# A change to a kernel

A Trainium2 kernel in raw Bass. Each change is traced through the code before it is run; then its result is given, and at the end why.

## The inputs

From the reference program:

~~~python
D_MODEL = 2048
BATCH = 1
SEQ = 256
DEPTH = 1
DEC_BATCH = 8
DEC_SEQ = 4
PAST_LEN = 2048
PAGE_SIZE = 128
HEAD_DIM = 128
MLSTM_HEADS = 8
GDN_HEADS = 8
MLSTM_WIDTH = MLSTM_HEADS * HEAD_DIM
GDN_WIDTH = GDN_HEADS * HEAD_DIM
MIX_WIDTH = MLSTM_WIDTH + GDN_WIDTH
CONV_W = 4
N_META = 16
CHUNK = 64
D_FF = -(-8 * D_MODEL // (3 * 256)) * 256
EPS = 1e-6
IN_SIZES = (MLSTM_WIDTH,) * 4 + (MLSTM_HEADS,) * 2 + (GDN_WIDTH,) * 4 + (GDN_HEADS,) * 2
IN_COLS = sum(IN_SIZES)
kernel_name = "hymba_mlstm_gdn_decode_step"
_drawn_inputs = setup_inputs
def setup_inputs(seed: int = 0) -> dict:
    key = jax.random.key(seed)
    ks = jax.random.split(key, 32)
    f32 = jnp.float32
    nrm = lambda k, shape, s: jax.random.normal(k, shape, f32) * s
    gain = lambda k, shape: 1.0 + 0.05 * jax.random.normal(k, shape, f32)
    dt = jnp.exp(jax.random.uniform(ks[20], (DEPTH, GDN_HEADS), f32, np.log(1e-3), np.log(1e-1)))
    return {
        "x_prompt": nrm(ks[0], (BATCH, SEQ, D_MODEL), 1.0),
        "x_sample": nrm(ks[1], (DEC_BATCH, DEC_SEQ, D_MODEL), 1.0),
        "state_mlstm_C": nrm(ks[2], (DEPTH, DEC_BATCH, MLSTM_HEADS, HEAD_DIM, HEAD_DIM), 0.1),
        "state_mlstm_n": nrm(ks[3], (DEPTH, DEC_BATCH, MLSTM_HEADS, HEAD_DIM), 0.5),
        "state_mlstm_m": 2.0 + nrm(ks[4], (DEPTH, DEC_BATCH, MLSTM_HEADS), 1.0),
        "state_gdn_S": nrm(ks[5], (DEPTH, DEC_BATCH, GDN_HEADS, HEAD_DIM, HEAD_DIM), 0.05),
        "state_gdn_conv": nrm(ks[6], (DEPTH, DEC_BATCH, CONV_W - 1, 3 * GDN_WIDTH), 0.5),
        "meta_tokens": nrm(ks[7], (N_META, D_MODEL), 1.0),
        "norm_pre_mix": gain(ks[8], (DEPTH, D_MODEL)),
        "norm_post_mix": gain(ks[9], (DEPTH, D_MODEL)),
        "norm_pre_ffn": gain(ks[10], (DEPTH, D_MODEL)),
        "norm_post_ffn": gain(ks[11], (DEPTH, D_MODEL)),
        "w_in": nrm(ks[12], (DEPTH, D_MODEL, IN_COLS), D_MODEL ** -0.5),
        "mlstm_b_i": nrm(ks[13], (DEPTH, MLSTM_HEADS), 0.1),
        "mlstm_b_f": 3.0 + nrm(ks[14], (DEPTH, MLSTM_HEADS), 0.5),
        "mlstm_norm": gain(ks[15], (DEPTH, MLSTM_HEADS, HEAD_DIM)),
        "gdn_conv_w": nrm(ks[16], (DEPTH, CONV_W, 3 * GDN_WIDTH), CONV_W ** -0.5),
        "gdn_A_log": jnp.log(jax.random.uniform(ks[17], (DEPTH, GDN_HEADS), f32, 1.0, 16.0)),
        "gdn_dt_bias": jnp.log(jnp.expm1(dt)),
        "gdn_norm": gain(ks[18], (DEPTH, GDN_HEADS, HEAD_DIM)),
        "w_out": nrm(ks[19], (DEPTH, MIX_WIDTH, D_MODEL), MIX_WIDTH ** -0.5),
        "w_gate_up": nrm(ks[21], (DEPTH, D_MODEL, 2 * D_FF), D_MODEL ** -0.5),
        "w_down": nrm(ks[22], (DEPTH, D_FF, D_MODEL), D_FF ** -0.5),
    }
def setup_inputs(seed=0):
    import zlib
    import numpy as np
    out = dict(_drawn_inputs(seed))
    spreads = {}
    factors = {}
    for name, (base, spread) in spreads.items():
        noise = np.random.default_rng([zlib.crc32(name.encode()), seed]).standard_normal(out[name].shape)
        drawn = base * np.exp(spread * noise) if base else spread * noise
        out[name] = __import__('jax').numpy.asarray(drawn.astype(out[name].dtype))
    for name, factor in factors.items():
        out[name] = (out[name] * factor).astype(out[name].dtype)
    return out
~~~

## The kernel

This version passes the check below. Parts that the changes do not touch are left out, as marked.

~~~python
from contextlib import ExitStack
import numpy as np
import concourse.bass as bass
from concourse import mybir
F32 = mybir.dt.float32
F32R = mybir.dt.float32r
U8 = mybir.dt.uint8
ALU = mybir.AluOpType
ACT = mybir.ActivationFunctionType
P = 128
D = 2048
KT = D // P
H = 8
# ... lines 14 to 16 left out
T = NP + NB * DEC
TP = 384
T2 = T - 2 * P
P2 = NP - 2 * P
NG = NB + 1
# ... lines 22 to 26 left out
TAPS = 4
# ... lines 28 to 32 left out
QS = float(P) ** -0.5
NEG = -1e30
EXP_LN_SET = 6
LEVELS = 7
TILE = [(0, 0, P), (1, P, P), (2, 2 * P, T2)]
def constant_tables():
# ... lines 39 to 42 left out
    cols = {}
# ... lines 44 to 56 left out
    at, out = {}, []
    n = 0
    for k, v in cols.items():
        at[k] = (n, n + v.shape[1])
        n += v.shape[1]
        out.append(v)
    joins = []
    for lower in (True, False):
        for lv in range(LEVELS):
# ... lines 66 to 78 left out
_, CONST_AT, _, _ = constant_tables()
CONST_W = max(b for _, b in CONST_AT.values())
class Steps:
    def __init__(self, sem, names):
        self.sem, self.names, self.done = sem, names.split(), 0
        self.n = len(self.names)
    def at(self, it, name):
        return it * self.n + (self.n + self.names.index(name) + 1)
    def before(self, it, name):
        return it * self.n + (self.n + self.names.index(name))
    def prev(self, it, name):
        return it * self.n + (self.names.index(name) + 1)
    def skip(self, eng, it, names):
        eng.wait_ge(self.sem, self.before(it, names[0]))
        eng.sem_inc(self.sem, len(names))
        for name in names:
            self.step(name)
    def step(self, name):
        assert self.names[self.done % self.n] == name, (name, self.names[self.done % self.n])
        self.done += 1
        return self.sem, 1
def build_layer(nc, A, O):
    with ExitStack() as ctx:
# ... lines 102 to 104 left out
        def sem(name):
            return ctx.enter_context(nc.semaphore(name))
# ... lines 107 to 111 left out
        first = ExitStack()
# ... lines 113 to 119 left out
        joins = sb("joins", [P, 2 * LEVELS, T], U8)
        norms = sb("norms", [P, 80])
        eps_c = sb("eps_c", [P, 3])
        sel = sb("sel", [H, P])
        rows_m = sb("rows_m", [H, 2 * T + NB * DEC])
        rows_g = sb("rows_g", [H, 3 * T])
# ... lines 126 to 130 left out
        cols = sb("cols", [P, 3, 6, H])
        def C(name, rows=P):
            a, b = CONST_AT[name]
            return cst[0:rows, a:b]
        ident, ones, mean = C("ident"), C("ones"), C("mean")
# ... lines 136 to 147 left out
        kn = m_("kn", [P, TP])
        qn = m_("qn", [P, T])
        dec = m_("dec", [P, T])
        k_tok = m_("k_tok", [P, 3, P])
        v_tok = m_("v_tok", [P, 3, P])
        fac = m_("fac", [P, T])
        gate = m_("gate", [P, T])
        mixf = m_("mixf", [P, T])
        sq = m_("sq", [P, 2, T])
# ... lines 157 to 160 left out
        cs = g_("cs", [P, 3, TP])
        kb = g_("kb", [P, T])
        qeg = g_("qeg", [P, T])
        decn = g_("decn", [P, T])
        nat = g_("nat", [P, TP])
        pb = g_("pb", [P, TP])
        tinv, uinv = g_("tinv", [P, 3, P]), g_("uinv", [P, 3, P])
        kh_tok = g_("kh_tok", [P, 3, P])
        nkd = g_("nkd", [P, T])
        nkdm = g_("nkdm", [P, NG, T2])
# ... lines 171 to 217 left out
        psum = ctx.enter_context(nc.psum_tensor("psum", [P, 8, 512], F32))
        def B(i, a=0, b=T):
            return psum[:, 2 + i, a:b]
# ... lines 221 to 225 left out
        const_in, small_in, x_in, conv_rows_in = sem("const_in"), sem("small_in"), [sem(f"x_in{t}") for t in range(3)], sem("conv_rows_in")
# ... lines 227 to 235 left out
        tail = Steps(sem("tail"), "c0 c1 c2 c3 c4 c5 n")
        tail_v = Steps(sem("tail_v"), "c0 c1 c2 c3 c4 c5 n")
        y_tok = raw[:, :, 0:12, :].rearrange("p b (t k) n -> p b t k n", t=3)
        U_G, U_M = 4, 4 + 4 * H
        U_O = U_M + 4 * H
# ... lines 241 to 254 stand in the diff
        m_pool = Steps(sem("m_pool"), "sel vm cdec")
        o_pe, o_act = Steps(sem("o_pe"), "ms"), Steps(sem("o_act"), "copy sq")
        f_act, f_dve = Steps(sem("f_act"), "e l s hi"), Steps(sem("f_dve"), "g a u h lo")
        half_done = sem("half_done")
        added = Steps(sem("added"), "0a 0b 1a 1b 2a 2b 3a 3b")
# ... lines 260 to 270 stand in the diff
                      + " " + each("ft"))
        n_pool = Steps(sem("n_pool"), each("x") + " " + each("fx"))
        class Unit:
            def __init__(self, base, it, i, per=4):
                self.u = base + per * it + i
                self.landed = 16 * ((base + i) // 2 - 1) + 8 * per * it
                self.slot = i % 2
# ... lines 278 to 287 left out
        def split_hi(act, w):
            act.wait_ge(raw_in[w.slot], w.landed)
            act.wait_ge(unit_done, w.u - 2)
            act.activation(whi[w.slot][:, :, :], raw[:, w.slot], ACT.Copy).then_inc(hi_done, 1)
        def split_lo(eng, w, done=lo_done):
            eng.wait_ge(hi_done, w.u)
            eng.tensor_tensor(wlo[w.slot][:, :, :], raw[:, w.slot], whi[w.slot][:, :, :].bitcast(F32),
                              ALU.subtract).then_inc(done, 1)
# ... lines 296 to 303 left out
        PARTS = 8
        def unit_part(pe, w, part, xh, xl, split=lo_pool):
            if part == 0:
                pe.wait_ge(split, w.u)
                pe.wait_ge(evac_done, w.u - 2)
            n = KT // PARTS
            ins = products(pe, psum[:, w.slot, 0:T], tiles(w, range(part * n, part * n + n), xh, xl),
# ... lines 311 to 319 stand in the diff
        def conv_groups(t):
            t = t[:, DEC0:DEC0 + (NB - 1) * GW + DEC]
            return bass.AP(t.tensor, t.offset, [list(t.ap[0]), [GW, NB], [1, DEC]])
        def stage_dst(i, kind):
            if i == 3:
# ... lines 325 to 341 left out
        def _(sp):
            xp, xs, meta = A["x_prompt"][0], A["x_sample"].rearrange("b t d -> (b t) d"), A["meta_tokens"]
            sp.dma_start(xtok[0:META, 0, :], meta).then_inc(x_in[0], 16)
            sp.dma_start(xtok[META:P, 0, :], xp[0:P - META, :]).then_inc(x_in[0], 16)
            sp.dma_start(xtok[:, 1, :], xp[P - META:2 * P - META, :]).then_inc(x_in[1], 16)
            sp.dma_start(xtok[0:P2, 2, :], xp[2 * P - META:SEQ, :]).then_inc(x_in[2], 16)
            sp.dma_start(xtok[P2:T2, 2, :], xs).then_inc(x_in[2], 16)
            sp.dma_start(raw[:, 1, :, 0:2 * H], w_in_v[:, :, 4 * W1:4 * W1 + 2 * H]).then_inc(gates_in, 16)
            sp.dma_start(raw[:, 1, :, 2 * H:4 * H], w_in_v[:, :, IN_COLS - 2 * H:IN_COLS]).then_inc(gates_in, 16)
# ... lines 351 to 391 left out
        def _(pool):
            for c in (a_pool, g_pool, m_pool, n_pool):
                pool.sem_inc(c.sem, c.n)
            pool.sem_inc(lo_pool, U_G + 3)
            def pads(h):
                pool.wait_ge(const_in, 16)
# ... lines 398 to 400 left out
            for n, part in enumerate((stage[:, :, 0:TAPS - 1], kn[:, T:TP])):
                pool.memset(part, 0.0).then_inc(*a_pool.step(f"z{n}"))
# ... lines 403 to 405 left out
            pool.memset(col_src[:, :, :], 0.0).then_inc(*a_pool.step("z2"))
            pool.dma_start(scan_m[:, :, :], A["scan_mask"]).then_inc(st_stored, 16)
            pool.wait_ge(joins_in, 16)
            pool.tensor_copy(joins[:, :, :], join_masks[:, :, :]).then_inc(*a_pool.step("joins"))
            pool.wait_ge(a_dve.sem, a_dve.at(0, "ci1"))
            pads(0)
            pool.wait_ge(a_dve.sem, a_dve.at(0, "cols"))
            pool.wait_ge(a_act.sem, a_act.at(0, "kh"))
            for n, part in enumerate((cs[:, :, T:TP], nat[:, T:TP], pb[:, T:TP])):
                pool.memset(part, 0.0).then_inc(*a_pool.step(f"z{3 + n}"))
# ... lines 416 to 425 left out
            def store_state(s_view, p_view, h):
                pool.dma_start(of(s_view, h), st_out[:, 0:NB, :]).then_inc(st_stored, 16)
                pool.dma_start(of(p_view, h), st_out[:, NB:NG, :]).then_inc(st_stored, 16)
            load_state(S_v, 0)
# ... lines 430 to 450 stand in the diff
                pool.tensor_tensor(st_out[:, 0:NB, :], st_in[:, :, :],
                                   dcs[:, 2:2 + NB].unsqueeze(2).to_broadcast([P, NB, P]), ALU.mult
                                   ).then_inc(*g_pool.step("sdec"))
                pool.wait_ge(evac_done, Unit(U_G, it, 2).u)
                pool.wait_ge(const_in, 16)
                pool.tensor_copy(conv_out[:, :, bass.ds(it, 1), 3 * NB:].rearrange("p c o r -> p (c o) r"),
                                 stage[:, :, DEC0 - 3:DEC0]).then_inc(*g_pool.step("save_p"))
                pool.wait_ge(const_in, 16)
# ... lines 459 to 464 stand in the diff
                pool.tensor_tensor(vm[:, :, :], wv[0:T2, 2, :].unsqueeze(1).to_broadcast([T2, NG, P]),
                                   C("gmask", T2).unsqueeze(2).to_broadcast([T2, NG, P]), ALU.mult
                                   ).then_inc(*g_pool.step("wm"))
                split_lo(pool, nxt[4], lo_pool)
                pool.wait_ge(g_pe.sem, g_pe.at(it, "o"))
                pool.wait_ge(g_pool.sem, g_pool.at(it, "sdec"))
                load_state(C_v, 0) if last else load_state(S_v, it + 1)
                pool.wait_ge(g_dve.sem, g_dve.at(it, "sp"))
                store_state(SO_s, SO_p, it)
# ... lines 474 to 476 left out
            pool.wait_ge(g_dve.sem, g_dve.at(H - 1, "mixlo"))
            pool.memset(vpad[:, T:TP], 0.0).then_inc(pads_ready, 1)
            def mlstm(it, last):
                split = (lambda i: None) if last else (lambda i: split_lo(pool, Unit(U_M, it, 4 + i), lo_pool))
                pool.wait_ge(m_pe.sem, m_pe.before(it, "bc"))
                pool.wait_ge(const_in, 16)
                pool.tensor_copy(sel[:, :], ident[0:H, bass.ds(it, 1)].to_broadcast([H, P])).then_inc(*m_pool.step("sel"))
                split(1)
                pool.wait_ge(m_act.sem, m_act.at(it, "v"))
                pool.wait_ge(m_pe.sem, m_pe.before(it, "bc"))
# ... lines 487 to 515 left out
            pool.wait_ge(m_act.sem, m_act.at(H - 1, "mixhi"))
            pool.wait_ge(m_dve.sem, m_dve.at(H - 1, "mixlo"))
# ... lines 518 to 537 left out
        def _(act):
# ... lines 539 to 562 left out
            w0 = [Unit(U_G, 0, i) for i in range(5)]
            act.wait_ge(a_dve.sem, a_dve.at(0, "ones"))
# ... lines 565 to 587 left out
            act.wait_ge(a_pool.sem, a_pool.at(0, "z0"))
# ... lines 589 to 613 left out
            s0 = lambda name, out, in_, fn, need=(), **kw: a(name, out, in_, fn, need, **kw)
# ... lines 615 to 617 left out
            def gdn(it, kind):
                early = kind == "g"
                nxt = [Unit(U_G, it, 4 + i) for i in range(5)]
                def taken(i):
                    if i < 3:
                        act.wait_ge(g_dve.sem, g_dve.prev(it, f"c{i}w3"))
                        act.wait_ge(g_pool.sem, g_pool.at(it, "save_d"))
                    else:
                        act.wait_ge(g_dve.sem, g_dve.at(it, "gate"))
                    evacuate(act, nxt[i], i, kind)
                go = to_unit(lambda i: split_hi(act, nxt[i]), taken)
                def s(name, out, in_, fn, need=(), slot=None, **kw):
                    if slot:
                        go(SLOT_G[slot])
                    for c, x in need:
# ... lines 633 to 646 stand in the diff
                def next_sigmoid(c):
                    if early:
                        sigmoid(s, g_dve, c)
                    else:
                        g_act.skip(act, it, [f"e{c}{x}" for x in "pdls"])
                for lv in range(1, LEVELS):
                    s(f"p{lv}", pb[:, 0:T], B(1), ACT.Copy, [(g_pe, f"p{lv}")], f"p{lv}")
                    if lv in (3, 6):
                        next_sigmoid(lv // 3 - 1)
# ... lines 656 to 669 stand in the diff
                gdn(it, "g")
            gdn(H - 1, "m")
            def mlstm(it, last):
                own = Unit(U_M, it, 3)
                nxt = [Unit(U_M, it, 4 + i) for i in range(5)]
# ... lines 675 to 678 left out
                def s(name, out, in_, fn, need=(), slot=None, **kw):
                    if slot:
                        go(SLOT_M[slot])
                    for c, x in need:
                        act.wait_ge(c.sem, c.at(it, x))
                    act.wait_ge(m_act.sem, m_act.before(it, name))
                    act.activation(out, in_, fn, **kw).then_inc(*m_act.step(name))
                go(0)
                act.wait_ge(evac_done, own.u)
                act.wait_ge(m_dve.sem, m_dve.before(it, "o1"))
                act.wait_ge(m_pe.sem, m_pe.before(it, "bc"))
# ... lines 690 to 693 left out
                act.wait_ge(m_pool.sem, m_pool.before(it, "sel"))
# ... lines 695 to 707 left out
            act.wait_ge(m_dve.sem, m_dve.at(H - 1, "mixlo"))
            with act.Fori(0, KT // 4) as it:
                for i in range(4):
# ... lines 711 to 713 left out
                    act.wait_ge(o_pe.sem, o_pe.before(m, "ms"))
                    act.wait_ge(o_act.sem, o_act.before(m, "copy"))
# ... lines 716 to 718 left out
                    act.activation(fsq[:, 0, :], psum[:, w.slot, 0:T], ACT.Square).then_inc(*o_act.step("sq"))
                    act.wait_ge(o_act.sem, o_act.at(m, "sq"))
                    act.sem_inc(evac_done, 1)
            def n(name, out, in_, fn, need=(), **kw):
                for c, x in need:
                    act.wait_ge(c.sem, c.at(0, x))
                act.wait_ge(n_act.sem, n_act.before(0, name))
                act.activation(out, in_, fn, **kw).then_inc(*n_act.step(name))
            split_hi(act, Unit(U_F, 0, 1))
            act.wait_ge(o_pe.sem, o_pe.at(KT - 1, "ms"))
            n("ln", frb[:, :], psum[:, 2, 0:T], ACT.Ln, scale=1.0 / KT, bias=eps_c[:, 0:1])
            n("r", frb[:, :], frb[:, :], ACT.Exp, scale=-0.5)
# ... lines 731 to 736 stand in the diff
                for j in range(4):
                    q = 4 * group + j
                    g, u = (Unit(base, it, i0 + 2 * j + x, per) for x in range(2))
                    if not (first and j == 0):
                        split_hi(act, u)
                    act.wait_ge(f_dve.sem, f_dve.at(q, "g"))
                    act.wait_ge(f_act.sem, f_act.before(q, "e"))
                    act.activation(fs[:, :], fe[:, :], ACT.Exp, scale=-1.0).then_inc(*f_act.step("e"))
                    act.wait_ge(f_act.sem, f_act.before(q, "l"))
# ... lines 746 to 752 stand in the diff
            def down(base, it, i0, per=24, last=False):
                for n_ in range(3 if last else 4):
                    split_hi(act, Unit(base, it, i0 + n_ + 1, per))
            gate_up(0, 0, U_F, 0, 0, first=True)
            with act.Fori(0, FG // 2) as it:
# ... lines 758 to 774 left out
        def _(pe):
# ... lines 776 to 778 left out
            def wait(it, *need):
                for c, x in need:
                    pe.wait_ge(c.sem, c.at(it, x))
            def mm(out, a, b, start=True, stop=True):
                return pe.matmul(out, a, b, start=start, stop=stop, skip_group_check=True)
            pe.wait_ge(const_in, 16)
# ... lines 785 to 792 left out
            for k in range(KT + 4):
                if k < KT:
                    if k >= 4:
                        wait(0, (a_act, f"xo{k - 4}"))
                    for t, s0, n in TILE:
                        ins = pe.transpose(psum[:, 2 + k % 4, s0:s0 + n], xtok[0:n, t, k * P:k * P + P], ident[0:n, 0:n])
                    ins.then_inc(*a_pe.step(f"x{k}"))
                if k == CONV_AT:
                    pe.wait_ge(rows_in, 16 * 8)
                    wait(0, (a_act, "ss2"))
# ... lines 803 to 805 left out
                    ins.then_inc(*a_pe.step("conv"))
                if k >= 4:
                    if k == 4:
                        pe.wait_ge(lo_done, U_G)
                        wait(0, (a_dve, "rb"), (a_dve, "n_in"))
                    wait(0, (a_dve, f"ul{k - 4}"))
# ... lines 812 to 817 left out
            wait(0, (a_act, "gates"))
            for q in range(4):
                ins = mm(psum[0:H, 2 + q, 0:T], ident[0:4 * H, q * H:q * H + H], gates[:, :])
            ins.then_inc(*a_pe.step("sel"))
# ... lines 822 to 824 left out
            wait(0, (a_dve, "bc"), (a_act, "kh"), (a_act, "wl"))
            for t in range(3):
                for q in range(6):
                    c0 = (t * 6 + q) * H
                    ins = mm(psum[:, 2, c0:c0 + H], col_src[:, q, t * P:t * P + P], ident[0:H, 0:H],
                             start=(t == 0 and q == 0), stop=(t == 2 and q == 5))
# ... lines 831 to 836 stand in the diff
                    while todo and (todo[0][0] <= slot or slot == 4 * PARTS):
# ... lines 838 to 863 stand in the diff
                        ins = pe.transpose(B(0, t * P, t * P + P), kn[:, t * P:t * P + P], ident)
                    ins.then_inc(*g_pe.step("tr"))
                def l0():
                    wait(it, (g_dve, "nat"), (g_pool, "ui"))
                    for t, s0, n in TILE:
                        ins = mm(B(2, s0, s0 + n), nat[:, t * P:t * P + P], ident[:, 0:n], t == 0, t == 2)
# ... lines 870 to 876 stand in the diff
                    return go
                def q(lv):
                    def go():
                        wait(it, (g_act, f"p{lv}"), (g_dve, f"u{lv - 1}"))
# ... lines 881 to 884 left out
                        ins.then_inc(*g_pe.step(f"q{lv}"))
                    return go
                def nkd_():
                    wait(it, (g_dve, f"u{LEVELS - 1}"), (g_dve, "qkd"), (g_dve, "kb2"))
                    for t, s0, n in TILE:
                        ins = mm(B(4, s0, s0 + n), k_tok[:, t, :], uinv[:, t, 0:n], t == 0, t == 2)
                    ins.then_inc(*g_pe.step("nkd"))
                def w0():
                    wait(it, (g_act, "vb2"))
                    mm(B(5, 0, P), uinv[:, 0, :], v_tok[:, 0, :]).then_inc(*g_pe.step("w0"))
                def s1():
                    wait(it, (g_act, "w0"), (g_dve, "kh2"))
                    mm(B(0, 0, P), kh_tok[:, 0, :], wv[:, 0, :]).then_inc(*g_pe.step("s1"))
                def w1():
                    wait(it, (g_dve, "s1"), (g_act, "nkd"))
                    mm(B(5, P, 2 * P), uinv[:, 1, :], v_tok[:, 1, :], True, False)
                    mm(B(5, P, 2 * P), nkd[:, P:2 * P], s_chunk[:, 0, :], False, True).then_inc(*g_pe.step("w1"))
                def s2():
                    wait(it, (g_act, "w1"))
                    mm(B(0, P, 2 * P), kh_tok[:, 1, :], wv[:, 1, :]).then_inc(*g_pe.step("s2"))
                def w2():
                    wait(it, (g_dve, "s2"), (g_dve, "nkdm"))
# ... lines 907 to 911 left out
                    mm(out, nkdm[:, NB, :], s_chunk[:, 1, :], False, True).then_inc(*g_pe.step("w2"))
                def o():
                    wait(it, (g_act, "w2"), (g_dve, "qeg"))
# ... lines 915 to 921 left out
                    ins.then_inc(*g_pe.step("o"))
                def st():
                    wait(it, (g_pool, "wm"), (g_dve, f"t{LEVELS - 1}"))
                    for bank, g0, gn in ((1, 0, 4), (2, 4, 4), (3, 8, 1)):
                        ins = mm(B(bank, 0, gn * P), kh_tok[0:T2, 2, :], vm[:, g0:g0 + gn, :])
# ... lines 927 to 940 stand in the diff
                    pe.wait_ge(pads_ready, H + 1)
                    for t in range(3):
                        pe.transpose(B(3, t * P, t * P + P), kn[:, t * P:t * P + P], ident)
                    for t in range(3):
                        ins = pe.transpose(B(4, t * P, t * P + P), vpad[:, t * P:t * P + P], ident)
                    ins.then_inc(*m_pe.step("tr"))
                def bc():
                    wait(it, (m_pool, "sel"))
                    pe.wait_ge(m_dve.sem, m_dve.before(it, "o1"))
                    mm(B(0, 0, T + NB * DEC), sel[:, :], rows_m[:, 0:T + NB * DEC])
                    mm(B(1), sel[:, :], rows_m[:, T + NB * DEC:]).then_inc(*m_pe.step("bc"))
                def sc():
                    wait(it, (m_act, "k"))
# ... lines 954 to 959 left out
                def num():
                    wait(it, (m_dve, "pm"), (m_act, "v"), (m_dve, "qi"))
# ... lines 962 to 967 left out
                def den():
                    wait(it, (m_dve, "nq"))
                    over_keys(2, lambda t: ones)
                    mm(B(2, NP, T), ones, nq[:, :], False, True).then_inc(*m_pe.step("den"))
                def st():
                    wait(it, (m_dve, "kw2"), (m_pool, "vm"), (m_dve, "dmax"))
# ... lines 974 to 981 left out
                def ms():
# ... lines 983 to 988 left out
            pe.wait_ge(m_dve.sem, m_dve.at(H - 1, "mixlo"))
# ... lines 990 to 999 left out
            pe.wait_ge(m_dve.sem, m_dve.at(H - 1, "mixlo"))
            def sum_squares(m):
                wait(m, (o_act, "sq"))
                first = isinstance(m, int) and m == 0
# ... lines 1004 to 1068 left out
        def _(dve):
# ... lines 1070 to 1073 left out
                def s(name, op, *args, need=(), **kw):
                    for c, x in need:
                        dve.wait_ge(c.sem, c.at(it, x))
                    dve.wait_ge(own.sem, own.before(it, name))
                    if op == dve.copy_predicated:
                        dve.sem_inc(join_turn, 1)
                    op(*args, **kw).then_inc(*own.step(name))
                return s
            copy, tt, ts, stt = dve.tensor_copy, dve.tensor_tensor, dve.tensor_scalar, dve.scalar_tensor_tensor
# ... lines 1083 to 1112 left out
            bias = lambda n: bias8[:, n:n + 1]
# ... lines 1114 to 1127 left out
            dve.wait_ge(a_pool.sem, a_pool.at(0, "z2"))
# ... lines 1129 to 1150 left out
            flat3 = lambda x: x[:, :, :].rearrange("p t n -> p (t n)")
# ... lines 1152 to 1158 left out
            def silu(s, ac):
                s("cs_p", tt, cs[:, :, 0:NP], cs[:, :, 0:NP], y[:, :, 0:NP], ALU.mult, need=[(ac, "e2s")])
                for c in range(3):
                    args = group_cols(cs[:, c, :]), group_cols(cs[:, c, :]), conv_groups(y[:, c, :]), ALU.mult
                    if c < 2:
                        dve.tensor_tensor(*args)
                    else:
                        s("cs_d", tt, *args)
            dve.wait_ge(pads_ready, 1)
            for c in range(3):
                dve.wait_ge(evac_done, Unit(U_G, 0, c).u)
                convolve(a, c, 0, range(TAPS))
            dve.wait_ge(a_pool.sem, a_pool.at(0, "z5"))
            silu(a, a_act)
            def gdn(it, last):
                nxt = [Unit(U_G, it, 4 + i) for i in range(3)]
                s = runner(g_dve, it)
                def next_conv(c, taps):
                    if last:
                        g_dve.skip(dve, it, [f"c{c}w{i}" for i in taps])
                        return
                    if taps[0] == 0:
# ... lines 1181 to 1227 stand in the diff
                s("mixlo", tt, mix_lo[:, bass.ds(it + H, 1), :].rearrange("p o t -> p (o t)"), mixf[:, :],
                  mix_hi[:, bass.ds(it + H, 1), :].rearrange("p o t -> p (o t)").bitcast(F32), ALU.subtract, need=[(g_act, "mixhi")])
            with dve.Fori(0, H - 1) as it:
                gdn(it, False)
            gdn(H - 1, True)
# ... lines 1233 to 1272 left out
            dve.sem_inc(lo_done, U_O - U_G - 3)
# ... lines 1274 to 1285 left out
                if k >= 2:
                    s(f"ul{k - 2}", stt, u_lo[:, k - 2, :], x2[:, k - 2, :], weight(2, k - 2), u_hi[:, k - 2, :].bitcast(F32),
                      ALU.mult, ALU.subtract, need=[(n_act, f"uh{k - 2}")])
            def gate_up(group, parity, base, it, i0, per=24, first=False):
                for j in range(4):
# ... lines 1291 to 1303 stand in the diff
                    s("h", tt, fh[:, :], fh[:, :], fe[:, :], ALU.mult)
                    s("lo", tt, h_lo[:, parity, j, :], fh[:, :], h_hi[:, parity, j, :].bitcast(F32), ALU.subtract,
                      need=[(f_act, "hi")])
            def down(group, base, it, i0, per=24, last=False):
                for n in range(4):
                    if not (last and n == 3):
                        split_lo(dve, Unit(base, it, i0 + n + 1, per))
                    for m, half in ((0, "a"), (2, "b")):
                        if half == "a":
                            dve.wait_ge(half_done, 4 * group + (n + 1))
                        else:
                            dve.wait_ge(unit_done, Unit(base, it, i0 + n, per).u)
                        dve.wait_ge(acc_zero, 1)
                        dve.wait_ge(added.sem, added.before(group, f"{n}{half}"))
                        dve.tensor_tensor(acc_s[:, 4 * n + m:4 * n + m + 2, :], acc_s[:, 4 * n + m:4 * n + m + 2, :],
                                          psum[:, 4 + m:6 + m, 0:T], ALU.add).then_inc(*added.step(f"{n}{half}"))
# ... lines 1320 to 1338 left out
def kernel(**inputs):
# ... lines 1340 to 1342 left out
    table, _, joins, scan_mask = constant_tables()
# ... lines 1344 to 1351 left out
~~~

## The check

Each version is built for the chip and then run in the instruction-level simulator with its race detector on. The run must end, and the outputs must be finite and agree with the reference within bounds. A version can fail by a data race, a semaphore race, a deadlock, NaN or inf, wrong values, a read of memory that it has not written, or a refusal by the build. The simulator fills memory that was never written with NaN and refuses most reads of bytes that still belong to an earlier tile. The race detector takes semaphore waits and drains, with what follows from them, as order. Queue order serves between TensorE's matmuls and transposes, except in the row-tile case below; on another engine it does not order a compute instruction's write after an earlier compute instruction's read, whatever the distance. It also counts as data races, when nothing orders them, two engines on one PSUM bank and 32-partition quadrant, reads included; two matmuls from different row tiles of one tiling mode into one bank and quadrant; and two Pool instructions in which different Q7 cores both read or both write the same 16 partitions, the cores being counted from each operand's start partition. A wait on an engine's compute instruction covers its earlier compute instructions. Most reads of SBUF or PSUM bytes last written under another tensor's name are refused, padding included.

## Change 1, to the kernel above

~~~diff
--- before.py
+++ after.py
@@ -241,14 +241,14 @@
         U_F = U_O + KT
         U_END = U_F + 12 * FG
         SPLIT_AT, CONV_AT = 3, 8
-        g_pe = Steps(sem("g_pe"), "bc ss kk tr l0 " + " ".join(f"p{i} q{i}" for i in range(1, LEVELS))
-                     + " nkd w0 s1 w1 s2 w2 o st ms")
-        g_act = Steps(sem("g_act"), "ln rs dec_exp vb0 vb1 vb2 z0 z1 z2 p1 p2 p3 e0p e0d e0l e0s p4 p5 p6 e1p e1d e1l e1s"
-                      + " nkd w0 w1 w2 osq e2p e2d e2l e2s oln ors esq mixhi")
-        g_dve = Steps(sem("g_dve"), "qn kn kb qeg d1 d2 d3 e0 e1 e2 qkd nat kb0 kb1 kb2 kh0 kh1 kh2 gate "
-                      + "t0 u0 t1 u1 c0w0 c0w1 t2 u2 c0w2 c0w3 t3 u3 t4 u4 c1w0 c1w1 t5 u5 c1w2 c1w3 t6 u6"
-                      + " nkdm s1 s2 c2w0 c2w1 c2w2 c2w3 so0 so1 sp cs_p cs_d omul omix mixlo")
-        g_pool = Steps(sem("g_pool"), "sel decn ti ui sdec save_p save_d wm")
+        g_pe = Steps(sem("g_pe"), "ss kk tr l0 " + " ".join(f"p{i} q{i}" for i in range(1, LEVELS))
+                     + " nkd w0 s1 w1 s2 w2 o st ms bc")
+        g_act = Steps(sem("g_act"), "dec_exp ln rs vb0 vb1 vb2 z0 z1 z2 p1 p2 p3 e0p e0d e0l e0s p4 p5 p6 e1p e1d e1l e1s"
+                      + " nkd w0 w1 w2 e2p e2d e2l e2s osq esq oln ors mixhi")
+        g_dve = Steps(sem("g_dve"), "e0 e1 e2 kn kb qn qeg d1 d2 d3 nat t0 u0 qkd kb0 kb1 kb2 t1 u1 kh0 kh1 kh2 gate"
+                      + " t2 u2 c0w0 c0w1 t3 u3 c0w2 c0w3 t4 u4 c1w0 c1w1 t5 u5 c1w2 c1w3 t6 u6"
+                      + " nkdm s1 c2w0 c2w1 s2 c2w2 c2w3 cs_p cs_d so0 so1 sp omul omix mixlo")
+        g_pool = Steps(sem("g_pool"), "decn ti ui sdec save_p save_d sel wm")
         m_pe = Steps(sem("m_pe"), "bc tr sc num den st ms")
         m_act = Steps(sem("m_act"), "q k vp oe v exp absd hsq ln rs mixhi")
         m_dve = Steps(sem("m_dve"), "o1 gate e0 e1 e2 kw0 kw1 kw2 pm qi nq dcp dmax drec h nm na np co0 co1 cp fg mixf mixlo")
@@ -260,11 +260,11 @@
         each = lambda *names: " ".join(f"{x}{k}" for k in range(KT) for x in names)
         skew = lambda early, late: " ".join([f"{early}{k}" for k in range(1)] + [x for k in range(1, KT) for x in
                                             (f"{early}{k}", f"{late}{k - 1}")] + [f"{late}{KT - 1}"])
-        a_pe = Steps(sem("a_pe"), "norms rb " + " ".join(f"x{k}" + (" conv" if k == CONV_AT else "") for k in range(KT)) + " sel cols")
+        a_pe = Steps(sem("a_pe"), "norms rb " + " ".join(f"x{k}" + (" conv" if k == CONV_AT else "") for k in range(KT)) + " sel cols bc")
         a_act = Steps(sem("a_act"), "ss0 ss1 ss2 ln r " + skew("xo", "uh") + " gates ea bexp abs aexp aln iexp em eg wl kh " + " ".join(f"e{c}{x}" for c in range(3) for x in "pdls") + " esq")
         a_dve = Steps(sem("a_dve"), "ones norms convw n_in dg0 dg1 dg2 rb " + skew("ut", "ul") + " ci0 ci1"
                       + " li yf0 yf1 b1 b2 lf sp lg bsc gsc c mx0 t8 mx1 ng0 ng1 msc r it wl0 wl1 ngg kh0 kh1 kh2 kh3 nb bc cols " + " ".join(f"c{c}w{i}" for c in range(3) for i in range(TAPS)) + " cs_p cs_d")
-        a_pool = Steps(sem("a_pool"), "z0 z1 z2 joins z3 z4 z5")
+        a_pool = Steps(sem("a_pool"), "z0 z1 z2 joins z3 z4 z5 sel")
         n_pe = Steps(sem("n_pe"), "ms2 ffn " + each("y"))
         n_act = Steps(sem("n_act"), "ln r " + each("sq", "uh") + " ln2 r2 " + each("fq") + " ln3 r3 " + each("yc"))
         n_dve = Steps(sem("n_dve"), " ".join((f"t{k} " if k < KT else "") + (f"ul{k - 2}" if k >= 2 else "") for k in range(KT + 2))
@@ -311,9 +311,9 @@
                            first=(part == 0), last=(part == PARTS - 1))
             if part == PARTS - 1:
                 ins.then_inc(unit_done, 1)
-        SLOT_G = dict(bc=0, ss=1)
-        for n, name in enumerate(g_pe.names[2:]):
-            SLOT_G[name] = min(4 * PARTS, 6 + n + (n > 21))
+        SLOT_G = dict(ss=0, kk=5, tr=6, l0=7, nkd=20, w0=21, s1=22, w1=23, s2=24, w2=25, o=27, st=28, ms=30, bc=31)
+        for n in range(1, LEVELS):
+            SLOT_G[f"p{n}"], SLOT_G[f"q{n}"] = 6 + 2 * n, 7 + 2 * n
         SLOT_M = dict(bc=1, tr=3, sc=5, num=11, den=13, st=16, ms=22)
         def group_cols(t, a=NP, w=DEC):
             return t[:, a:a + NB * w].rearrange("p (b w) -> p b w", w=w)
@@ -430,21 +430,23 @@
             pool.wait_ge(a_dve.sem, a_dve.at(0, "c2w3"))
             pool.wait_ge(m_out, 32)
             split_lo(pool, Unit(U_G, 0, 4), lo_pool)
+            def select(head, counter, step):
+                pool.wait_ge(const_in, 16)
+                pool.tensor_copy(sel[:, :], ident[0:H, bass.ds(head, 1)].to_broadcast([H, P])).then_inc(*counter.step(step))
+            select(0, a_pool, "sel")
             def gdn(it, last):
                 nxt = [Unit(U_G, it, 4 + i) for i in range(5)]
-                pool.wait_ge(g_pe.sem, g_pe.before(it, "bc"))
-                pool.wait_ge(const_in, 16)
-                pool.tensor_copy(sel[:, :], ident[0:H, bass.ds(it, 1)].to_broadcast([H, P])).then_inc(*g_pool.step("sel"))
+                pool.wait_ge(g_act.sem, g_act.at(it, "dec_exp"))
+                pool.wait_ge(g_dve.sem, g_dve.before(it, "e0"))
+                pool.tensor_tensor(decn[:, :], dec[:, :], C("neg_strict"), ALU.mult).then_inc(*g_pool.step("decn"))
+                pool.wait_ge(g_pe.sem, g_pe.prev(it, "bc"))
+                for name, buf in (("ti", tinv), ("ui", uinv)):
+                    pool.tensor_tensor(buf[:, :, :], ident.unsqueeze(1).to_broadcast([P, 3, P]),
+                                       ident.unsqueeze(1).to_broadcast([P, 3, P]), ALU.mult).then_inc(*g_pool.step(name))
                 if not last:
                     pool.wait_ge(g_dve.sem, g_dve.prev(it, "c2w3"))
                     pads(it + 1)
                 split_lo(pool, nxt[1], lo_pool)
-                pool.wait_ge(g_act.sem, g_act.at(it, "dec_exp"))
-                pool.wait_ge(g_dve.sem, g_dve.before(it, "qn"))
-                pool.tensor_tensor(decn[:, :], dec[:, :], C("neg_strict"), ALU.mult).then_inc(*g_pool.step("decn"))
-                for name, buf in (("ti", tinv), ("ui", uinv)):
-                    pool.tensor_tensor(buf[:, :, :], ident.unsqueeze(1).to_broadcast([P, 3, P]),
-                                       ident.unsqueeze(1).to_broadcast([P, 3, P]), ALU.mult).then_inc(*g_pool.step(name))
                 pool.wait_ge(st_loaded, 16 * (it + 1))
                 pool.wait_ge(g_dve.sem, g_dve.at(it, "d3"))
                 pool.wait_ge(st_stored, 32 * it + 16)
@@ -459,6 +461,10 @@
                 pool.tensor_copy(conv_out[:, :, bass.ds(it, 1), 0:3 * NB].rearrange("p c o (b r) -> p (c o) b r", r=3),
                                  stage[:, :, DEC0:XW].rearrange("p c (b w) -> p c b w", w=GW)[:, :, :, GW - 3:GW]
                                  ).then_inc(*g_pool.step("save_d"))
+                if last:
+                    g_pool.skip(pool, it, ["sel"])
+                else:
+                    select(it + 1, g_pool, "sel")
                 split_lo(pool, nxt[2], lo_pool)
                 split_lo(pool, nxt[3], lo_pool)
                 pool.wait_ge(g_act.sem, g_act.at(it, "w2"))
@@ -633,14 +639,13 @@
                         act.wait_ge(c.sem, c.at(it, x))
                     act.wait_ge(g_act.sem, g_act.before(it, name))
                     act.activation(out, in_, fn, **kw).then_inc(*g_act.step(name))
+                s("dec_exp", dec[:, :], dec[:, :], ACT.Exp, [(g_dve, "e2")])
+                s("ln", sq[:, :, :], psum[:, 5:8:2, 0:T], ACT.Ln, [(g_pe, "ss")], bias=eps_c[:, 0:1])
+                s("rs", sq[:, :, :], sq[:, :, :], ACT.Exp, scale=-0.5)
                 go(0)
-                s("ln", sq[:, :, :], psum[:, 5:7, 0:T], ACT.Ln, [(g_pe, "ss")], "ss", bias=eps_c[:, 0:1])
-                s("rs", sq[:, :, :], sq[:, :, :], ACT.Exp, scale=-0.5)
-                s("dec_exp", dec[:, :], dec[:, :], ACT.Exp, [(g_dve, "e2")], "bc")
                 for t in range(3):
                     s(f"vb{t}", v_tok[:, t, :], B(5, t * P, t * P + P), ACT.Copy, [(g_pe, "tr")], "tr",
                       scale=cols[:, t, 4, bass.ds(it, 1)])
-                act.wait_ge(g_dve.sem, g_dve.before(it, "qn"))
                 s("z0", gate[:, :], stage_z[:, :], ACT.Exp, scale=-1.0)
                 s("z1", gate[:, :], gate[:, :], ACT.Ln, bias=eps_c[:, 1:2])
                 s("z2", gate[:, :], gate[:, :], ACT.Exp, scale=-1.0)
@@ -656,14 +661,14 @@
                 s("nkd", nkd[:, :], B(4), ACT.Copy, [(g_pe, "nkd")], "nkd")
                 for t in range(3):
                     s(f"w{t}", wv[:, t, :], B(5, t * P, t * P + P), ACT.Copy, [(g_pe, f"w{t}")], f"w{t}")
-                s("osq", sq[:, 0, :], B(4), ACT.Square, [(g_pe, "o")], "o")
                 next_sigmoid(2)
-                s("oln", fac[:, :], B(5), ACT.Ln, [(g_pe, "ms")], "ms", bias=eps_c[:, 0:1])
-                s("ors", fac[:, :], fac[:, :], ACT.Exp, scale=-0.5)
+                s("osq", fac[:, :], B(4), ACT.Square, [(g_pe, "o")], "o")
                 if early:
                     s("esq", sq[:, :, :], cs[:, 0:2, 0:T], ACT.Square, [(g_dve, "cs_d")])
                 else:
                     g_act.skip(act, it, ["esq"])
+                s("oln", fac[:, :], B(5), ACT.Ln, [(g_pe, "ms")], "ms", bias=eps_c[:, 0:1])
+                s("ors", fac[:, :], fac[:, :], ACT.Exp, scale=-0.5)
                 go(4 * PARTS)
                 s("mixhi", mix_hi[:, bass.ds(it + H, 1), :].rearrange("p o t -> p (o t)"), mixf[:, :], ACT.Copy, [(g_dve, "omix")])
             with act.Fori(0, H - 1) as it:
@@ -731,6 +736,7 @@
             for k in range(KT):
                 n(f"sq{k}", fs16[:, k, :], x2[:, k, :], ACT.Square, [(n_pool, f"x{k}")])
                 n(f"uh{k}", u_hi[:, k, :], x2[:, k, :], ACT.Copy, scale=norms[:, 2 * KT + k:2 * KT + k + 1])
+            split_hi(act, Unit(U_F, 0, 2))
             n("ln2", frb[:, :], psum[:, 4, 0:T], ACT.Ln, [(n_pe, "ms2")], scale=1.0 / KT, bias=eps_c[:, 0:1])
             n("r2", frb[:, :], frb[:, :], ACT.Exp, scale=-0.5)
             def gate_up(group, parity, base, it, i0, per=24, first=False):
@@ -746,7 +752,8 @@
                     act.activation(fs[:, :], fs[:, :], ACT.Ln, bias=eps_c[:, 1:2]).then_inc(*f_act.step("l"))
                     act.wait_ge(f_act.sem, f_act.before(q, "s"))
                     act.activation(fs[:, :], fs[:, :], ACT.Exp, scale=-1.0).then_inc(*f_act.step("s"))
-                    split_hi(act, Unit(base, it, i0 + 2 * j + 2, per))
+                    if not (first and j == 0):
+                        split_hi(act, Unit(base, it, i0 + 2 * j + 2, per))
                     act.wait_ge(f_dve.sem, f_dve.at(q, "h"))
                     act.wait_ge(f_act.sem, f_act.before(q, "hi"))
                     act.activation(h_hi[:, parity, j, :], fh[:, :], ACT.Copy).then_inc(*f_act.step("hi"))
@@ -831,6 +838,10 @@
             ins.then_inc(*a_pe.step("cols"))
             for part in range(PARTS):
                 unit_part(pe, Unit(U_G, 0, 3), part, u_hi, u_lo, lo_done)
+            def broadcast():
+                for row in range(3):
+                    ins = mm(B(row), sel[:, :], rows_g[:, row * T:row * T + T])
+                return ins
             def interleave(steps, slots, unit):
                 todo = [(slots[name], name, fn) for name, fn in steps]
                 for slot in range(4 * PARTS + 1):
@@ -838,26 +849,21 @@
                         todo.pop(0)[2]()
                     if slot < 4 * PARTS and unit is not None:
                         unit_part(pe, unit(slot // PARTS), slot % PARTS, u_hi, u_lo)
-            def gdn(it):
-                def bc():
-                    wait(it, (g_pool, "sel"))
-                    pe.wait_ge(g_dve.sem, g_dve.before(it, "qn"))
-                    for q, (bank, row) in enumerate(((0, 0), (1, 1), (2, 2))):
-                        ins = mm(B(bank), sel[:, :], rows_g[:, row * T:row * T + T])
-                    ins.then_inc(*g_pe.step("bc"))
+            def gdn(it, last):
                 def ss():
-                    pe.wait_ge(g_act.sem, g_act.prev(it, "esq"))
+                    for c, x in ((g_act, "esq"), (g_act, "oln"), (g_dve, "sp")):
+                        pe.wait_ge(c.sem, c.prev(it, x))
                     mm(B(3), ones, sq[:, 0, :])
-                    mm(B(4), ones, sq[:, 1, :]).then_inc(*g_pe.step("ss"))
+                    mm(B(5), ones, sq[:, 1, :]).then_inc(*g_pe.step("ss"))
                 def kk():
-                    wait(it, (g_act, "ln"), (g_dve, "kb"))
+                    wait(it, (g_act, "ln"), (g_dve, "qn"))
                     for t, s0, n in TILE:
                         mm(B(3, s0, s0 + n), kn[:, t * P:t * P + P], kb[:, s0:s0 + n], t == 0, t == 2)
                     for t, s0, n in TILE:
                         ins = mm(B(4, s0, s0 + n), kn[:, t * P:t * P + P], qn[:, s0:s0 + n], t == 0, t == 2)
                     ins.then_inc(*g_pe.step("kk"))
                 def tr():
-                    wait(it, (g_dve, "e2"))
+                    wait(it, (g_dve, "kn"))
                     for t in range(3):
                         pe.transpose(B(5, t * P, t * P + P), cs[:, 2, t * P:t * P + P], ident)
                     for t in range(3):
@@ -870,7 +876,7 @@
                     ins.then_inc(*g_pe.step("l0"))
                 def p(lv):
                     def go():
-                        wait(it, (g_dve, f"t{lv - 1}"), (g_dve, "kb"))
+                        wait(it, (g_dve, f"t{lv - 1}"))
                         for t, s0, n in TILE:
                             ins = mm(B(1, s0, s0 + n), nat[:, t * P:t * P + P], tinv[:, t, 0:n], t == 0, t == 2)
                         ins.then_inc(*g_pe.step(f"p{lv}"))
@@ -927,14 +933,22 @@
                     ins.then_inc(*g_pe.step("st"))
                 def ms():
                     wait(it, (g_act, "osq"))
-                    mm(B(5), mean, sq[:, 0, :]).then_inc(*g_pe.step("ms"))
-                return [("bc", bc), ("ss", ss), ("kk", kk), ("tr", tr), ("l0", l0)] \
+                    mm(B(5), mean, fac[:, :]).then_inc(*g_pe.step("ms"))
+                def bc():
+                    if last:
+                        g_pe.skip(pe, it, ["bc"])
+                    else:
+                        wait(it, (g_pool, "sel"), (g_dve, "so1"))
+                        broadcast().then_inc(*g_pe.step("bc"))
+                return [("ss", ss), ("kk", kk), ("tr", tr), ("l0", l0)] \
                     + [x for lv in range(1, LEVELS) for x in ((f"p{lv}", p(lv)), (f"q{lv}", q(lv)))] \
-                    + [("nkd", nkd_), ("w0", w0), ("s1", s1), ("w1", w1), ("s2", s2), ("w2", w2), ("o", o), ("st", st), ("ms", ms)]
+                    + [("nkd", nkd_), ("w0", w0), ("s1", s1), ("w1", w1), ("s2", s2), ("w2", w2), ("o", o), ("st", st), ("ms", ms), ("bc", bc)]
             wait(0, (a_act, "esq"))
+            pe.wait_ge(a_pool.sem, a_pool.at(0, "sel"))
+            broadcast().then_inc(*a_pe.step("bc"))
             with pe.Fori(0, H - 1) as it:
-                interleave(gdn(it), SLOT_G, lambda i: Unit(U_G, it, 4 + i))
-            interleave(gdn(H - 1), SLOT_G, lambda i: Unit(U_G, H - 1, 4 + i))
+                interleave(gdn(it, False), SLOT_G, lambda i: Unit(U_G, it, 4 + i))
+            interleave(gdn(H - 1, True), SLOT_G, lambda i: Unit(U_G, H - 1, 4 + i))
             def mlstm(it):
                 def tr():
                     wait(it, (m_act, "vp"))
@@ -1181,47 +1195,52 @@
                         dve.wait_ge(evac_done, nxt[c].u)
                         dve.wait_ge(pads_ready, it + 2)
                     convolve(s, c, it + 1, taps)
-                s("qn", stt, qn[:, :], cs[:, 0, 0:T], QS, sq[:, 0, :], ALU.mult, ALU.mult, need=[(g_act, "rs")])
-                s("kn", tt, kn[:, 0:T], cs[:, 1, 0:T], sq[:, 1, :], ALU.mult)
-                s("kb", tt, kb[:, :], kn[:, 0:T], B(1), ALU.mult, need=[(g_pe, "bc")])
+                dve.wait_ge(g_pe.sem, g_pe.prev(it, "bc"))
+                for t, s0, n in TILE:
+                    s(f"e{t}", stt, dec[:, s0:s0 + n], B(0, s0, s0 + n), cols[:, t, 2, bass.ds(it, 1)],
+                      C("cap_g")[:, s0:s0 + n], ALU.add, ALU.min)
+                s("kn", tt, kn[:, 0:T], cs[:, 1, 0:T], sq[:, 1, :], ALU.mult, need=[(g_act, "rs")])
+                s("kb", tt, kb[:, :], kn[:, 0:T], B(1), ALU.mult)
+                s("qn", stt, qn[:, :], cs[:, 0, 0:T], QS, sq[:, 0, :], ALU.mult, ALU.mult)
                 s("qeg", tt, qeg[:, :], qn[:, :], B(2), ALU.mult)
                 s("d1", copy, dcs[:, 0:1], B(2, 2 * P - 1, 2 * P))
                 s("d2", copy, dcs[:, 1:2], B(2, NP - 1, NP))
                 s("d3", copy, dcs[:, 2:2 + NB], group_cols(B(2))[:, :, DEC - 1])
-                for t, s0, n in TILE:
-                    s(f"e{t}", stt, dec[:, s0:s0 + n], B(0, s0, s0 + n), cols[:, t, 2, bass.ds(it, 1)],
-                      C("cap_g")[:, s0:s0 + n], ALU.add, ALU.min)
-                s("qkd", tt, dec[:, :], dec[:, :], B(4), ALU.mult, need=[(g_pe, "kk"), (g_pool, "decn")])
-                s("nat", tt, nat[:, 0:T], decn[:, :], B(3), ALU.mult)
+                s("nat", tt, nat[:, 0:T], decn[:, :], B(3), ALU.mult, need=[(g_pe, "kk"), (g_pool, "decn")])
+                def join(lv):
+                    mask = lambda n: joins[:, n, :]
+                    t_src, u_src, by = (B(2), nat[:, 0:T], "l0") if lv == 0 else (B(2), B(3), f"q{lv}")
+                    s(f"t{lv}", dve.copy_predicated, flat3(tinv)[:, 0:T], mask(lv), t_src, need=[(g_pe, by), (g_pool, "ui")])
+                    s(f"u{lv}", dve.copy_predicated, flat3(uinv)[:, 0:T], mask(LEVELS + lv), u_src)
+                join(0)
+                s("qkd", tt, dec[:, :], dec[:, :], B(4), ALU.mult)
                 for t in range(3):
                     s(f"kb{t}", ts, k_tok[:, t, :], B(0, t * P, t * P + P), cols[:, t, 3, bass.ds(it, 1)], None, ALU.mult,
                       need=[(g_pe, "tr")])
+                join(1)
                 for t in range(3):
                     s(f"kh{t}", ts, kh_tok[:, t, :], B(0, t * P, t * P + P), cols[:, t, 5, bass.ds(it, 1)], None, ALU.mult)
                 s("gate", tt, gate[:, :], gate[:, :], stage_z[:, :], ALU.mult, need=[(g_act, "z2")])
-                join = lambda n: joins[:, n, :]
-                s("t0", dve.copy_predicated, flat3(tinv)[:, 0:T], join(0), B(2), need=[(g_pe, "l0"), (g_pool, "ti")])
-                s("u0", dve.copy_predicated, flat3(uinv)[:, 0:T], join(LEVELS), nat[:, 0:T], need=[(g_pool, "ui")])
-                for lv in range(1, LEVELS):
-                    if lv in (2, 3, 5, 6):
-                        next_conv(lv // 4, (0, 1) if lv in (2, 5) else (2, 3))
-                    s(f"t{lv}", dve.copy_predicated, flat3(tinv)[:, 0:T], join(lv), B(2), need=[(g_pe, f"q{lv}")])
-                    s(f"u{lv}", dve.copy_predicated, flat3(uinv)[:, 0:T], join(LEVELS + lv), B(3))
+                join(2)
+                for lv in range(3, LEVELS):
+                    next_conv((lv - 3) // 2, (0, 1) if lv % 2 else (2, 3))
+                    join(lv)
                 s("nkdm", tt, nkdm[:, :, :], nkd[:, 2 * P:T].unsqueeze(1).to_broadcast([P, NG, T2]),
                   C("gmask_rows").rearrange("p (g t) -> p g t", g=NG), ALU.mult, need=[(g_act, "nkd")])
                 s("s1", copy, s_chunk[:, 0, :], B(0, 0, P), need=[(g_pe, "s1")])
+                next_conv(2, (0, 1))
                 s("s2", stt, s_chunk[:, 1, :], s_chunk[:, 0, :], dcs[:, 0:1], B(0, P, 2 * P), ALU.mult, ALU.add,
                   need=[(g_pe, "s2")])
-                next_conv(2, range(TAPS))
+                next_conv(2, (2, 3))
+                if last:
+                    g_dve.skip(dve, it, ["cs_p", "cs_d"])
+                else:
+                    silu(s, g_act)
                 for n in range(2):
                     s(f"so{n}", tt, st_out[:, 4 * n:4 * n + 4, :], st_out[:, 4 * n:4 * n + 4, :],
                       B(1 + n, 0, 512).rearrange("p (g e) -> p g e", g=4), ALU.add, need=[(g_pe, "st"), (g_pool, "sdec")])
                 dve.wait_ge(st_stored, 32 * it + 16)
                 s("sp", stt, st_out[:, NB, :], s_chunk[:, 1, :], dcs[:, 1:2], B(3, 0, P), ALU.mult, ALU.add)
-                if last:
-                    g_dve.skip(dve, it, ["cs_p", "cs_d"])
-                else:
-                    silu(s, g_act)
                 s("omul", stt, mixf[:, :], B(4), norms[:, bass.ds(72 + it, 1)], fac[:, :], ALU.mult, ALU.mult,
                   need=[(g_act, "ors")])
                 s("omix", tt, mixf[:, :], mixf[:, :], gate[:, :], ALU.mult)
@@ -1291,13 +1310,15 @@
                     q = 4 * group + j
                     bank = 2 * (j % 2)
                     if first and j == 0:
+                        split_lo(dve, Unit(U_F, 0, 2))
                         dve.wait_ge(n_act.sem, n_act.at(0, "r2"))
                     else:
                         split_lo(dve, Unit(base, it, i0 + 2 * j + 1, per))
                     s = runner(f_dve, q)
                     dve.wait_ge(unit_done, Unit(base, it, i0 + 2 * j, per).u)
                     s("g", tt, fe[:, :], psum[:, bank, 0:T], frb[:, :], ALU.mult)
-                    split_lo(dve, Unit(base, it, i0 + 2 * j + 2, per))
+                    if not (first and j == 0):
+                        split_lo(dve, Unit(base, it, i0 + 2 * j + 2, per))
                     s("a", tt, fe[:, :], fe[:, :], fs[:, :], ALU.mult, need=[(f_act, "s")])
                     dve.wait_ge(unit_done, Unit(base, it, i0 + 2 * j + 1, per).u)
                     s("u", tt, fh[:, :], psum[:, bank + 1, 0:T], frb[:, :], ALU.mult)
~~~

### Trace

1. The hunks in order.
 - Step lists: `g_pe` loses its leading `bc` and gets it last. `g_act`, `g_dve` and `g_pool` are reordered.
 - `a_pe` gains `bc`, `a_pool` gains `sel`.
 - `SLOT_G` becomes explicit slots.
 - Pool: `select` fills `sel` for head 0 before the loop and for head `it + 1` after `save_d`. `decn`, `ti`, `ui` move to the front.
 - ACT: `dec_exp` goes first. `ln` reads `psum[:, 5:8:2]`. `osq` writes `fac`, and `e2*`, `esq` move around it.
 - ACT norms and FFN: the split of `Unit(U_F, 0, 2)` moves ahead of `ln2`.
 - PE: `broadcast` writes B(0), B(1), B(2), once before the loop and then at the end of each head. `ss` writes B(3) and B(5), and `kk`, `tr`, `p` and `ms` change waits or operands.
 - DVE: `e0..e2` come first, behind `g_pe.prev(it, "bc")`. Joins, convolutions and `silu` are interleaved anew. The low split of U_F unit 2 moves.

2. Do the issued names still follow the lists?
 - DVE issues e0 e1 e2 kn kb qn qeg d1 d2 d3 nat t0 u0 qkd kb0..2 t1 u1 kh0..2 gate t2 u2. Then lv=3 gives c0w0 c0w1 t3 u3, lv=4 gives c0w2 c0w3, lv=5 gives c1w0 c1w1, lv=6 gives c1w2 c1w3. Next come nkdm s1 c2w0 c2w1 s2 c2w2 c2w3 cs_p cs_d so0 so1 sp omul omix mixlo. This equals the list.
 - ACT issues dec_exp ln rs vb z, and at the end e2*, osq, esq, oln, ors, mixhi. This matches.
 - Pool's `sel` follows `save_d`, and the last head skips it.
 - The assert in `step` closes this for both kinds of head.

3. Slots: ss 0, kk 5, tr 6, l0 7, p1 8, q1 9, up to p6 18, q6 19, then nkd 20, w0 21, s1 22, w1 23, s2 24, w2 25, o 27, st 28, ms 30, bc 31. They rise, so `interleave`, which pops in list order, pops each step at its own slot.

4. Could c2w0, now between s1 and s2, close a cycle? It waits for evacuation of `nxt[2]`. That unit's parts sit in slots 16 to 23. PE passes w1 at slot 23 once s1 and nkd are done, and then finishes the unit. ACT copies w1 and enters `go(SLOT_G["w2"])`, which is 25, before it waits for PE w2. `to_unit` is left out; with a turn due by slot 25 the evacuation comes before ACT blocks. The printed order shows no cycle.

5. Banks in the steady state, for example it=3.
 - The broadcast that ends head 2 waits for `(g_dve, "so1")`. That covers DVE's reads of B(1) and B(2) by so0 and so1, and the earlier read of B(0) by s2.
 - DVE in head 3 waits `g_pe.prev(3, "bc")` = 3n + n. With n = 25 names (ss kk tr l0, twelve p/q, nkd w0 s1 w1 s2 w2 o st ms bc), this is 100. The count starts at 25 and each head adds 25, so 100 means heads 0, 1 and 2 are complete, including the third head's `bc`. That is the right broadcast.
 - ss overwrites B(3) and B(5) after sp and oln.
 - kk overwrites B(4) after qn, which is later than the previous omul on DVE.
 - tr overwrites B(0) after kn, which is later than e2.
 - l0 overwrites B(2) after nat, which is later than d3.
 - p1 overwrites B(1) after t0, which is later than kb.
 The steady state closes.

6. The first trip: which instruction writes B(0) for head 0, and does e0 wait for it?
 - Writer: `wait(0, (a_act, "esq"))`, then `pe.wait_ge(a_pool.sem, a_pool.at(0, "sel"))`, then `broadcast().then_inc(*a_pe.step("bc"))`. Its increment goes to `a_pe.sem`, not to `g_pe.sem`.
 - Reader: `dve.wait_ge(g_pe.sem, g_pe.prev(it, "bc"))`, then `s("e0", stt, dec[...], B(0, ...), ...)`.
 - `prev(0, "bc")` = 0*25 + 24 + 1 = 25.

7. What brings `g_pe.sem` to 25? `at(0, "ss")` = 0 + 25 + 0 + 1 = 26, so the count must hold 25 before any counted step. Pool's own counters show this: `pool.sem_inc(c.sem, c.n)`. The corresponding line for `g_pe` is left out, but every counted `g_pe` step comes after it. The broadcast adds nothing to `g_pe.sem`, and the Fori follows it directly. So whichever line supplies the 25, it is not the completion of the broadcast. Even on PE's own stream just ahead of it, it would prove nothing about those matmuls.

8. Could an unprinted wait on `a_pe`'s `bc` order them? Before the change `a_pe.names` had no `bc`, so an unchanged line could not look it up. The diff adds no such wait either. The DVE code from the end of `gdn`'s conv helper to e0 is fully in the diff and waits only on `g_pe`.

9. Could another path order e0?
 - e0 also waits for `own.before(0, "e0")`, DVE's own counter.
 - Before it, DVE has run `silu(a, a_act)`, ending in `cs_d`. ACT's `esq` in the a-phase squares the conv result (the step follows the e2 steps in `a_act`; its line is left out). PE waits for that esq before the broadcast.
 - Those edges run towards PE, so none returns to DVE before e0.
 - The later `kn` waits for `(g_act, "rs")`, hence PE's ss, which was issued after the broadcast, so kb and qeg on B(1) and B(2) are safe. That wait comes after e0, e1 and e2.
 In head 0 these three read bank 2 with nothing between them and PE's write of it.

10. The form of the failure: PE writes bank 2 on all four quadrants while DVE may read the same bank. The Trainium skill says in its PSUM page that TensorE and VectorE on one bank and quadrant must be kept apart by semaphores, and that the hardware does not arbitrate. Even without overlap in time, the read is unordered against the write. If DVE goes first it takes the bank's earlier contents into `dec`. The detector needs only the missing order.

11. Remaining places.
 - Pool's `decn` waits for `dec_exp`, and nat waits for `decn`.
 - The next e0 overwrites `dec` after the previous bc, which on PE is later than o.
 - `fac` written by osq is read by PE ms. oln overwrites it after ms.
 - `sq` rewritten by esq is read by ss behind `prev(it, "esq")`. kn and qn of the head have finished by then, through the join chain.
 - `sel` for the next head is rewritten at Pool's save_d. The broadcast reading the old value preceded this head's ss, and save_p waits for the evacuation of unit 2, which PE finishes later. This closes.
 - ACT's early split waits only for `unit_done` of U_F unit 0 and the raw load. The PE lines for it are left out, and nothing printed shows a cycle.

12. Weighing: names, slots, steady-state banks and reuse of `sel` and `fac` hold. The first head's broadcast is signalled on `a_pe` while its first reader waits on a `g_pe` value already supplied by initialisation. That missing edge holds on every schedule and is met before any later effect such as wrong values. The semaphore wait itself is consistently counted, so it is not the semaphore that races. The forecast is a data race on PSUM bank 2 between PE's broadcast and DVE's e0.

Verdict before the run: it fails with a data race (chance of passing: 5 in 100).

### Result

The version failed with a data race.

~~~text
PsumBankConflict: PSUM bank conflict (core 0): PE WRITE(psum) and the earlier DVE READ(psum) both use PSUM bank 2, partitions 0-31, and nothing orders them: the earlier instruction is DVE instruction #98 and engine PE is only synchronized with DVE instructions through #96.
Prior Instruction I-7001 : DVE TensorScalarPtr out=[dt.float32@dec_set+128:[[304, 128], [1, 128]]] in=[dt.float32@psum_set+1152:[[4096, 128], [1, 128]], dt.float32@cols_set:R[DVE_tmp_7006][[144, 128], [1, 1]], dt.float32@cst_set+512:[[1897, 128], [1, 128]]] op0=AluOpType.add reverse0=False op1=AluOpType.min reverse1=False apply_transpose=False is_tensor_scalar_addr=False is_scalar_tensor_tensor=True is_tensor_tensor_scan=False negate_second_output=False  update:S[g_dve]++1
Current Instruction I-2897 :  PE Matmult wait:S[a_pool]>=16 out=[dt.float32@psum_set+1024:[[4096, 128], [1, 304]]] in=[dt.float32@rows_g_set:[[912, 8], [1, 304]], dt.float32@sel_set:[[128, 8], [1, 128]]] start_tensor_calc=True stop_tensor_calc=True tile_size=(32, 128) tile_position=(0, 0) 
~~~

## Trying a fix

Trace steps 6 to 9 found this. The Matmult waiting for `S[a_pool]>=16` is the prologue broadcast writing B(0); DVE #98, reading at `psum+1152`, is head 0's e1, and PE's order reaches only DVE #96. DVE needs one wait on `a_pe`'s `bc` before its loop.

~~~diff
--- before.py
+++ after.py
@@ -1247,4 +1247,5 @@
                 s("mixlo", tt, mix_lo[:, bass.ds(it + H, 1), :].rearrange("p o t -> p (o t)"), mixf[:, :],
                   mix_hi[:, bass.ds(it + H, 1), :].rearrange("p o t -> p (o t)").bitcast(F32), ALU.subtract, need=[(g_act, "mixhi")])
+            dve.wait_ge(a_pe.sem, a_pe.at(0, "bc"))
             with dve.Fori(0, H - 1) as it:
                 gdn(it, False)
~~~

The wait counts the prologue's last matmul, so e0, e1 and e2 follow all three bank writes; `dec_exp` carries that order to Pool, where `prev(0, "bc")` is also vacuous. The broadcast needs only earlier DVE work, so no cycle appears. `a_pe` is likely primed by its own length, as `a_pool` is. The remaining risk is a fault hidden behind this first one, such as in left-out slot turns or the earlier U_F split. Chance of passing: 85 in 100.

The patched version passed the check.

The pass confirms that one wait on `a_pe` orders the first head's reads and that the check finds no second fault behind it; the patched version was not run on a chip. It cures the fault and adds no needless order: the wait stands once before the loop, and the broadcast still ends each head but the last, which skips it. That `a_pe` is primed rests on a left-out line, though the pass supports it.

## Why change 1 failed

A compute producer taken out of a loop is ordered before its first consumer on another engine only by a wait that rests, directly or through other engines, on its completion or on that of a later compute instruction or drain of its engine; a loop counter's previous-trip value is met from the start. The old kernel ran `bc` inside each head, and `kb` waited for that head's `(g_pe, "bc")` before any DVE read of those banks. Later heads are ordered by the `g_pe` count.

A chip would be harmed too: `dec` can be built from the bank's old contents, and the Trainium skill's PSUM page says that accesses which overlap on one bank and quadrant raise an error and return wrong data. The chip outcome is not run.

The trace in hindsight. The forecast was right. Steps 6 to 9 decided it, apart from their counts.
False are the counts of step 5 ("25 names", "this is 100"): the list has 26 names, and `prev(3, "bc")` is 104. Step 6 has "0*25 + 24 + 1 = 25"; the value is 26. Step 7 has "0 + 25 + 0 + 1 = 26" and "hold 25"; the values are 27 and 26. The argument survives, since both sides shift by one. Step 1 says that the broadcast runs at the end of each head; the last head skips it.
Step 11 is also false on `sel`: `save_p` waits for `Unit(U_G, it, 2)`, which PE finished before the broadcast that this head reads, so that wait does not order the rewrite. The conclusion holds by another path: Pool waits for `g_dve.at(it, "d3")` before `sdec`, and `d3` follows `kn`, which waits for `rs` and hence for PE's `ss`, issued after the broadcast.
Step 4 on `to_unit`, step 7 on the initial increment, step 9 on `esq` and step 11 on the FFN split leaned on left-out lines. The result and the pass of the patched version settle the missing edge, and in the simulator show no deadlock in steps 4 and 11.

To carry over. When a producer step moves from the head of a loop body to the end of the previous trip, check that the first trip's consumer stands behind a wait that the peeled first producer, or a later step of its engine, must satisfy, directly or through other engines; a wait on a loop counter whose previous-trip value is already met at the start does not order it.
